# A change to a kernel

A Trainium2 kernel in raw Bass. Each change is traced through the code before it is run; then its result is given, and at the end why.

## The inputs

From the reference program:

~~~python
D_MODEL = 1024
BATCH = 1
SEQ = 256
DEPTH = 1
DEC_BATCH = 8
DEC_SEQ = 1
PAST_LEN = 2048
PAGE_SIZE = 128
HEAD_DIM = 64
N_HEADS = 8
ATTN_W = N_HEADS * HEAD_DIM
N_IDX_HEADS = 8
IDX_DIM = 64
TOPK_MAX = 256
N_MEM = 256
N_MEM_HEADS = 4
MEM_W = N_MEM_HEADS * HEAD_DIM
CONV_W = 256
CONV_K = 3
N_BRANCH = 3
N_GROUPS = 4
EXPERTS_PER_GROUP = 8
N_EXPERTS = N_GROUPS * EXPERTS_PER_GROUP
TOP_E = 2
D_EXPERT = 256
ROPE_THETA = 10000.0
ALPHA = (2.0 * DEPTH) ** 0.25
BETA = (8.0 * DEPTH) ** -0.25
QBLOCK = 32
LN_EPS = 1e-5
NEG = -1e30
SPLIT_SIZES = (CONV_W, CONV_W, CONV_W, ATTN_W, ATTN_W, ATTN_W,
               N_IDX_HEADS * IDX_DIM, IDX_DIM, N_IDX_HEADS, MEM_W, N_BRANCH * D_MODEL)
D_IN = sum(SPLIT_SIZES)
kernel_name = "hybrid_conv_dsa_mem_hiermoe_step"
~~~

The reference program's inputs, by name, type and shape:

~~~text
x_prompt: float32 [1, 256, 1024]
x_sample: float32 [8, 1, 1024]
mem_prompt: float32 [1, 256, 1024]
cache_k: float32 [1, 160, 128, 8, 64]
cache_v: float32 [1, 160, 128, 8, 64]
cache_k_idx: float32 [1, 160, 128, 64]
state_conv: float32 [1, 8, 2, 256]
cache_mem_k: float32 [1, 8, 256, 4, 64]
cache_mem_v: float32 [1, 8, 256, 4, 64]
page_table: int32 [8, 16]
w_in: float32 [1, 1024, 6216]
b_gate: float32 [1, 3072]
conv_w: float32 [1, 3, 256]
w_br_conv: float32 [1, 256, 1024]
w_br_attn: float32 [1, 512, 1024]
w_br_mem: float32 [1, 256, 1024]
w_o: float32 [1, 1024, 1024]
w_mem_k: float32 [1, 1024, 256]
w_mem_v: float32 [1, 1024, 256]
ln1_g: float32 [1, 1024]
ln1_b: float32 [1, 1024]
w_group: float32 [1, 1024, 4]
b_group: float32 [1, 4]
w_expert: float32 [1, 1024, 32]
b_expert: float32 [1, 32]
w_up: float32 [1, 32, 1024, 512]
w_down: float32 [1, 32, 256, 1024]
ln2_g: float32 [1, 1024]
ln2_b: float32 [1, 1024]
~~~

## The kernel

This version passes the check below. Parts that the changes do not touch are left out, as marked.

~~~python
from contextlib import ExitStack
import concourse.bass as bass
import numpy as np
from concourse import mybir
F32 = mybir.dt.float32
I32 = mybir.dt.int32
U32 = mybir.dt.uint32
ALU = mybir.AluOpType
ACT = mybir.ActivationFunctionType
AX = mybir.AxisListType
D = 1024
KT = D // 128
SEQ, NS = 256, 8
# ... lines 14 to 16 left out
H, HD = 8, 64
NMH = 4
AW = H * HD
U0, CB0, CC0, Q0, K0, V0, QI0, KI0, WI0, QM0, G0 = 0, 256, 512, 768, 1280, 1792, 2304, 2816, 2880, 2888, 3144
DIN = G0 + 3 * D
TOPP = SEQ // 4
# ... lines 23 to 27 left out
NEG = -1e30
DROPPED = -3e38
# ... lines 30 to 35 left out
TOK = SEQ + NS
# ... lines 37 to 43 left out
UPS, WPQ = 4, 6
WIDE = 4096
PAIRS = QUADS // 2
PC = 8 * CAP
XBANK = (6, 7, 5, 3)
EARLY_JOBS, CHUNK6_JOBS = 5, 11
# ... lines 50 to 65 stand in the diff
def const_table():
    p = np.arange(128)
    inv = (10000.0 ** (-np.arange(32) / 32)).astype(np.float32)
# ... lines 69 to 74 left out
    causal = np.zeros((128, 2, SEQ), np.float32)
    for t in range(2):
        causal[:, t] = np.where(np.arange(SEQ)[None, :] <= (p + 128 * t)[:, None], 0.0, NEG)
# ... lines 78 to 101 left out
    where, at = {}, 0
# ... lines 103 to 106 left out
def layer(nc, a, o):
    where, table = const_table()
    nconst = table.shape[1]
    ctx = ExitStack()
    with ctx:
        def sb(name, words, dt=F32):
            return ctx.enter_context(nc.sbuf_tensor(name, [128, words], dt))
        def sem(name):
            return ctx.enter_context(nc.semaphore(name))
        cst = sb("cst", nconst)
        ring = sb("ring", SLOTS * UNIT)
        proj_t = sb("proj", 3 * G0)
# ... lines 119 to 124 left out
        idx_sb = sb("idx", 16, I32)
        page_sb = sb("page", 1, I32)
        cnt_u = sb("cnt_u", 1, U32)
        bank = [ctx.enter_context(nc.psum_tensor(f"bank{i}", [128, 512], F32)) for i in range(8)]
        def c(name):
            at, w = where[name]
            return cst[:, at:at + w]
        ident = c("ident")
        ones = c("ones")
        proj = proj_t[:, :].rearrange("p (t n) -> p t n", t=3)
# ... lines 135 to 139 left out
        convT, attnT, memoT = brT[:, 0:2, :], brT[:, 2:6, :], brT[:, 6:8, :]
        def gate_bank(n):
            return 5 if n % 2 == 0 else 4 if n < 8 else 6
        def slot(n):
# ... lines 144 to 154 left out
        Kg = scB.rearrange("p (i n) -> p i n", n=AW)
# ... lines 156 to 158 left out
        at = 0
# ... lines 160 to 163 left out
        at = 20 * TOK
# ... lines 165 to 177 left out
        def mi(words):
            at = used[0]
# ... lines 180 to 186 left out
        small = mi(64)
        stT = mi(32)
        convw = mi(6)
        wi_s = mi(24)
        stats = mi(64)
# ... lines 192 to 197 left out
        causal = c("causal").rearrange("p (t n) -> p t n", t=2)
        spare = [NT * TOK]
        def sp_(n):
            at = spare[0]
# ... lines 202 to 204 left out
        ssc, sbias, mxs, esum, rsum, mxb, mxw = (sp_(n) for n in (136, 17, 8, 8, 8, 8, 128))
        PB_new, vsb, bg = sp_(80), sp_(128), sp_(24)
        qrep, qmrep = proj[:, 2, 0:512], proj[:, 2, QM0:QM0 + 256]
# ... lines 208 to 210 left out
        P1 = [proj[:, t, QI0:QI0 + 512] for t in range(2)]
        P2 = [proj[:, t, U0:U0 + 512] for t in range(2)]
        knew, vnew = proj[:, 0, Q0:Q0 + 512], proj[:, 1, Q0:Q0 + 512]
        mbias = proj[:, 1, K0:K0 + 384]
        mb = [mbias[:, 0:128], mbias[:, 128:384]]
# ... lines 216 to 219 left out
        T_JOBS = [((lambda k: lambda t: memtok[:, t, 128 * k:128 * k + 128])(k), False, [(memT[:, k, :], 0, 256)])
# ... lines 221 to 232 left out
        def score_bank(n):
            return bank[2 + n] if n < 2 else bank[n % 2]
        def job_bank(n):
            return 2 + n % 2 if EARLY_JOBS <= n < CHUNK6_JOBS else n % 2
        OUT_V = 16 * 6
# ... lines 238 to 259 left out
        g4, b4 = causal[:, 0, :], causal[:, 1, :]
# ... lines 261 to 274 left out
            return (RUN_UNITS - w + NWS - 1) // NWS
        cst_in, x_in, page_in, kidx_in = sem("cst_in"), sem("x_in"), sem("page_in"), sem("kidx_in")
# ... lines 277 to 283 stand in the diff
        xt_ps, xt_sb, xt_sa = sem("xt_ps"), sem("xt_sb"), sem("xt_sa")
        proj_free, gate_ps, act_gate = sem("proj_free"), sem("gate_ps"), sem("act_gate")
        st_ps, st_sb, qr_ps, xr_ready = (sem(n) for n in ("st_ps", "st_sb", "qr_ps", "xr_ready"))
        qr_sb, mk_free = sem("qr_sb"), sem("mk_free")
        rep_ps, rep_sb = sem("rep_ps"), sem("rep_sb")
        kt_ps, kt_sb, ks_ps, ks_sb = sem("kt_ps"), sem("kt_sb"), sem("ks_ps"), sem("ks_sb")
        cnt_sb, cnt_ps = sem("cnt_sb"), sem("cnt_ps")
        comp_in, comp_ps = sem("comp_in"), sem("comp_ps")
# ... lines 292 to 298 stand in the diff
        sa_d, sa_p, sa_a = sem("sa_d"), sem("sa_p"), sem("sa_a")
        br_ps, br_done, att_ready = sem("br_ps"), sem("br_done"), sem("att_ready")
# ... lines 301 to 322 left out
        o_v, o_mem, o_conv = sem("o_v"), sem("o_mem"), sem("o_conv")
        dchain, achain, pchain = sem("dchain"), sem("achain"), sem("pchain")
# ... lines 325 to 329 left out
        def unit_sem(n):
            return unit_in[n % SLOTS1 if n < NU_WO else SLOTS1 + n - NU_WO]
        def unit_loads(n):
            dst = slot(unit_slot(n))
# ... lines 334 to 344 left out
            if n < NU_BR:
                col = G0 + 256 * (n - NU_GATE)
                return [(dst.rearrange("p (k n) -> p k n", k=KT),
                         w_in[:, col:col + 256].rearrange("(k p) n -> p k n", p=128))]
            d2 = dst.rearrange("p (k n) -> p k n", k=2)
# ... lines 350 to 355 left out
        UC = []
        for n in range(NU1):
            UC.append((UC[n - SLOTS1] if SLOTS1 <= n < NU_WO else 0) + 16 * len(unit_loads(n)))
        w_up, w_dn = a["w_up"][0], a["w_down"][0]
        @block.sync
        def _(sp):
            xp = a["x_prompt"][0].rearrange("(t p) n -> p t n", p=128)
            sp.dma_start(xtok[:, 0:2, 0:512], xp[:, :, 0:512]).then_inc(x_in, 16)
            sp.dma_start(xtok[:, 0:2, 512:1024], xp[:, :, 512:1024]).then_inc(x2_in, 16)
            sp.dma_start(xtok[0:NS, 2, :], a["x_sample"].rearrange("b t n -> (b t) n")).then_inc(xs_in, 16)
            for n in range(NU1):
                old = n - SLOTS1
                if 0 <= old < NU_GATE:
                    sp.wait_ge(unit_used, old + 1)
# ... lines 370 to 376 stand in the diff
                e = e0 + 2 * (u % 2)
                at = 2048 * (u // 2) if u < UPS else 0
                s = (w_up if u < UPS else w_dn)[e + j, :, :].rearrange("(p r) n -> p (r n)", p=128)
                sp.dma_start(home[w][j], s[:, at:at + 2048]).then_inc(quad_in[w], 16)
            def expert_unit(w, u, e0):
# ... lines 382 to 387 left out
                if u < UPS:
                    s = w_up[bass.ds(e, 2), :, :].rearrange("j (p r) n -> p j (r n)", p=128)
                    at = 2048 * (u // 2)
                else:
                    s = w_dn[bass.ds(e, 2), :, :].rearrange("j (p r) n -> p j (r n)", p=128)
                    at = 0
                sp.dma_start(d, s[:, :, at:at + 2048]).then_inc(quad_in[w], 16)
# ... lines 395 to 401 left out
            for p, n in enumerate(units):
                w = p % NWS
                if p == 0:
                    sp.wait_ge(sa_p, SA_VALUES)
# ... lines 406 to 450 left out
        def _(pe):
# ... lines 452 to 458 left out
            for half in range(2):
                pe.wait_ge((x_in, x2_in)[half], 16)
# ... lines 461 to 471 left out
            def search_step():
                pe.wait_ge(cnt_sb, step[0] + 1)
                mm(bank[6][:, 0:1], c("block"), small[:, 0:1], start=True, stop=True).then_inc(cnt_ps, 1)
                step[0] += 1
            def chunk(i, then=None):
# ... lines 477 to 480 left out
                for k in range(KT):
# ... lines 482 to 484 left out
                    if k % 4 == 0:
                        pe.wait_ge(unit_sem(n), UC[n])
# ... lines 487 to 556 left out
            def turn_job(n):
                src, samples, _ = T_JOBS[n]
# ... lines 559 to 607 left out
            def sample_max(s, heads):
                pe.wait_ge(sa_d, 6 * s + 1)
                tr(bank[7][0:heads, 0:128], mxs[:, 0:heads]).then_inc(sa_p, 1)
            def sample_spread(s, heads):
                pe.wait_ge(sa_d, 6 * s + 2)
                mm(bank[7][:, 128:128 + heads], mxw[0:heads, :], ident[0:heads, 0:heads], start=True, stop=True)\
                    .then_inc(sa_p, 1)
            def sample_sum(s, heads):
                pe.wait_ge(sa_d, 6 * s + 4)
                mm(bank[7][:, 136:136 + heads], c("block"), esum[:, 0:heads], start=True, stop=True).then_inc(sa_p, 1)
            def sample_values(s, heads, n_i, probs, vals):
# ... lines 619 to 625 left out
                last.then_inc(sa_p, 1)
            def sample_turn(s, heads):
                pe.wait_ge(sa_d, 6 * s + 6)
                tr(bank[7][:, 0:128], vsb).then_inc(sa_p, 1)
# ... lines 630 to 645 left out
            def gate_tile(n, then=None, part=None):
# ... lines 647 to 649 left out
                elif n == 0:
                    pe.wait_ge(qr_sb, 1)
# ... lines 652 to 655 left out
                if n % 2 == 0 and part != 1:
                    pe.wait_ge(unit_sem(u), UC[u])
# ... lines 658 to 676 left out
            mm(bank[7][:, 153:154], c("block"), small[:, 12:13], start=True, stop=True).then_inc(comp_ps, 1)
# ... lines 678 to 680 left out
            mm(bank[7][:, 157:159], c("block"), small[:, 13:15], start=True, stop=True).then_inc(comp_ps, 1)
# ... lines 682 to 698 left out
            def scores(p):
                if p == 0:
# ... lines 701 to 706 stand in the diff
                    for n in (2 * p, 2 * p + 1):
                        h = n if n < NMH else n - NMH
                        q_, k_ = (qmT, mkT) if n < NMH else (qT, kT)
                        p0 = 64 * (n % 2)
                        at, w = keys_of(t, n)
                        last = mm(score_bank(n)[:, at:at + w], q_[p0:p0 + 64, h // 2, 128 * t:128 * t + 128],
                                  k_[p0:p0 + 64, h // 2, 0:w], start=True, stop=True)
                        if t == 1:
# ... lines 715 to 720 stand in the diff
                for j in range(4):
                    last = mm(bank[7][32 * j:32 * j + 32, 384:416], Alo4[:, j, g, :],
                              Ahi4[:, j, g, :], start=(g == 0), stop=(g == NPG - 1))
# ... lines 724 to 730 stand in the diff
            def turn(n):
                pe.wait_ge(at_p, n + 1)
                if n >= 2:
                    pe.wait_ge(at_pt, n - 1)
                for t in range(2):
                    at, w = keys_of(t, n)
                    for kt in range(w // 128):
                        to = 128 * t if kt == 0 else 256 + (128 * t if n < NMH else 0)
                        last = tr(bank[2 + n % 2][:, to:to + 128], P1[n % 2][:, at + 128 * kt:at + 128 * kt + 128])
                last.then_inc(at_t, 1)
            def values(p):
                pe.wait_ge(at_pt, 2 * p + 2)
                if p:
                    pe.wait_ge(at_oe, p)
                for kt in range(2):
                    for n in (2 * p, 2 * p + 1):
                        mem = n < NMH
                        h = n if mem else n - NMH
                        p0 = 64 * (n % 2)
                        v_ = mv_tok[:, kt, HD * h:HD * h + HD] if mem else proj[:, kt, V0 + HD * h:V0 + HD * h + HD]
# ... lines 751 to 753 left out
                        if kt == 1:
                            last.then_inc(at_v, 1)
            gate_tile(14, part=0)
            def branch_tile(j):
                br, n = j // KT, j % KT
                b = bank[5 + j % 2]
                if j < 2:
                    pe.wait_ge(act_gate, NT)
                    pe.wait_ge(at_oe, 2)
                else:
                    pe.wait_ge(br_done, j - 1)
                k0, nk = ((0, 2), (6, 2), (2, 4))[br]
                for k in range(nk):
                    u = NU_BR + (0, 1, 2)[br] + k // 2
                    w2 = slot(unit_slot(u)).rearrange("p (k n) -> p k n", k=2)
                    if n == 0 and k % 2 == 0:
                        pe.wait_ge(unit_sem(u), UC[u])
                    last = mm(b[:, 0:TOK], w2[:, k % 2, 128 * n:128 * n + 128], brT[:, k0 + k, 0:TOK],
                              start=(k == 0), stop=(k == nk - 1))
# ... lines 773 to 802 stand in the diff
            sample_values(1, H, 17, lambda i: PB_past[:, 64 * i:64 * i + 80] if i < 16 else PB_new,
                          lambda i: Vg[:, i, :] if i < 16 else vnew)
            for j in range(10, 13):
                branch_tile(j)
            sample_turn(1, H)
            for j in range(13, 16):
                branch_tile(j)
            def wo(k):
                u = NU_WO + k // 2
                if k % 2 == 0:
                    pe.wait_ge(unit_sem(u), UC[u])
                return slot(unit_slot(u)).rearrange("p (k n) -> p k n", k=2)[:, k % 2, :]
# ... lines 815 to 822 left out
            pe.wait_ge(at_oe, 6)
            for n in range(KT):
                branch_tile(2 * KT + n)
# ... lines 826 to 1160 left out
                mm(bank[4][:, 0:256], ident, ys, start=True, stop=True).then_inc(back_ps, 1)
            pe.wait_ge(q_ready, 1)
            mm(bank[5][:, 0:2], fourth, stats[:, 48:50], start=True, stop=True).then_inc(q_ps, 1)
# ... lines 1164 to 1175 stand in the diff
            for i in range(2):
                act.dma_start(lnrow[8 * i:8 * i + 8, :], a[("ln1_g", "ln1_b")[i]][0].rearrange("(k p) -> k p", p=128))\
# ... lines 1178 to 1184 left out
            for g in range(16):
# ... lines 1186 to 1188 left out
                act.activation(kt4[g % 2], bank[7][:, :], ACT.Copy).then_inc(kt_sb, 1)
# ... lines 1190 to 1193 left out
            def turned(n):
                act.wait_ge(tr_ps, n + 1)
                b = bank[job_bank(n)]
                for dst, lo, hi in T_JOBS[n][2]:
                    last = act.activation(dst, b[:, lo:hi], ACT.Copy)
# ... lines 1199 to 1204 left out
            act.activation(bg, bank[7][:, 288:312], ACT.Copy, scale=0.5).then_inc(st_sb, 1)
            for n in range(EARLY_JOBS, NTA):
                if n == KT + 4:
                    act.wait_ge(o_v, OUT_V)
                turned(n)
                if n == KT + 9:
                    act.wait_ge(qr_ps, 1)
                    act.wait_ge(o_conv, 48)
                    act.activation(qrep, bank[5][:, :], ACT.Copy).then_inc(qr_sb, 1)
# ... lines 1214 to 1218 left out
            def sample_exp(s, heads, n_i):
                act.wait_ge(sa_d, 6 * s + 3)
                act.activation(ssc[:, 0:n_i * heads], ssc[:, 0:n_i * heads], ACT.Exp).then_inc(sa_a, 1)
            act.wait_ge(st_sb, 1)
            def gate_out(n):
                act.wait_ge(gate_ps, n + 1)
                if n == 18:
                    act.wait_ge(idx_ready, 1)
                act.activation(gate[n], bank[gate_bank(n)][:, 0:TOK], ACT.Tanh, bias=bg[:, n:n + 1], scale=0.5)\
                    .then_inc(act_gate, 1)
            gate_out(0)
            turned(NTA)
            turned(NTA + 1)
            for n in range(1, 4):
                gate_out(n)
            sample_exp(0, NMH, 16)
            for n in range(4, 11):
                gate_out(n)
            def index_relu(i):
                act.wait_ge(is_ps, i + 1)
                if i == 0:
                    act.wait_ge(o_mem, 32)
# ... lines 1241 to 1257 stand in the diff
                st = 8 * (n % 2)
                for t in range(2):
                    at, w = keys_of(t, n)
# ... lines 1261 to 1275 stand in the diff
                    act.wait_ge(at_t, n + 1)
                    if n >= 2:
                        act.wait_ge(at_v, n - 1)
                    act.activation(P2[n % 2][:, 0:keys_in(n)], bank[2 + n % 2][:, 0:keys_in(n)], ACT.Copy)\
                        .then_inc(at_pt, 1)
                if p == 0:
                    gate_out(14)
                if p + 1 < PAIRS_H:
                    exps(2 * p + 2)
                    exps(2 * p + 3)
                ahead, behind = PAIR_TILES[p]
                if ahead is not None:
                    gate_out(ahead)
# ... lines 1289 to 1294 stand in the diff
            act.wait_ge(sa_p, SA_VALUES)
            act.dma_start(xres[:, 0:2, :], a["x_prompt"][0].rearrange("(t p) n -> p t n", p=128)).then_inc(xres_in, 16)
# ... lines 1297 to 1304 left out
            act.activation(xres[:, 0:2, :], xres[:, 0:2, :], ACT.Copy, scale=ALPHA).then_inc(xr_ready, 1)
            act.activation(xres[0:NS, 2, :], xres[0:NS, 2, :], ACT.Copy, scale=ALPHA).then_inc(xr_ready, 1)
            for j in range(4):
                for name, dst in (("ln2_g", g4), ("ln2_b", b4)):
                    act.dma_start(dst[32 * j:32 * j + 32, :], a[name][:, 256 * j:256 * j + 256].broadcast_to([32, 256]))\
# ... lines 1310 to 1314 left out
            def h_turned(i, t):
                for half in range(2):
                    act.wait_ge(ht_ps, i + half)
                    act.activation(hT[:, 4 * half:4 * half + 4, 128 * t:128 * t + 128],
                                   bank[5 + half][:, :].rearrange("p (k n) -> p k n", k=4), ACT.Copy).then_inc(ht_sb, 1)
# ... lines 1320 to 1323 left out
            act.activation(hT[:, :, 256:264], bank[7][:, 0:64].rearrange("p (k n) -> p k n", k=KT),
                           ACT.Copy).then_inc(ht_sb, 1)
# ... lines 1326 to 1328 left out
            act.activation(rt[:, 96:132], rt[:, 96:132], ACT.Exp).then_inc(exp_ready, 1)
            def second_gathered(i):
                act.wait_ge(gat_ps, i + 1)
                act.activation(xTe[1][:, 2 * i:2 * i + 2, :].rearrange("p k n -> p (k n)"),
                               bank[7 if i == 2 else 6][:, :], ACT.Copy).then_inc(gat_sb, 1)
            def gathered(pair, half):
                for i in range(2):
                    act.wait_ge(gat_ps, 4 * (pair - 1) + 2 * half + i + 1)
                    k = 4 * half + 2 * i
                    act.activation(xTe[pair % 2][:, k:k + 2, :].rearrange("p k n -> p (k n)"), bank[6 + i][:, :],
                                   ACT.Copy).then_inc(gat_sb, 1)
            def first_gathered(i):
                act.wait_ge(first_ps, 3 + i)
                act.activation(xTe[0][:, 2 * i:2 * i + 2, 128:256],
                               bank[6 + i % 2][:, 0:256].rearrange("p (k n) -> p k n", k=2), ACT.Copy).then_inc(first_sb, 1)
            for b in range(2):
                act.wait_ge(first_ps, b + 1)
                act.activation(xTe[0][:, 4 * b:4 * b + 4, 0:128],
                               bank[6 + b][:, :].rearrange("p (k n) -> p k n", k=4), ACT.Copy).then_inc(first_sb, 1)
            for q in range(QUADS):
                act.wait_ge(used_w, WPQ * q + UPS)
                act.activation(th, bank[5][:, 0:256], ACT.Tanh, scale=0.5).then_inc(up_th, 1)
                act.wait_ge(gt_ps, q + 1)
                act.activation(GT[q % 2][:, 0:264], bank[7][:, 0:264], ACT.Copy).then_inc(gt_sb, 1)
# ... lines 1353 to 1359 left out
                act.activation(hT2.rearrange("p f n -> p (f n)"), bank[5][:, 0:256], ACT.Copy).then_inc(ht2_sb, 1)
# ... lines 1361 to 1363 left out
                act.activation(Ysb[:, 0:512], bank[6][:, :], ACT.Copy).then_inc(y_act, 1)
# ... lines 1365 to 1370 left out
            def more(it):
# ... lines 1372 to 1375 left out
                act.activation(GT[0][:, 0:264], bank[5][:, 0:264], ACT.Copy).then_inc(more_xe, 1)
                act.wait_ge(used_w, WPQ * QUADS + WPQ * it + UPS)
                act.activation(th, bank[5][:, 0:256], ACT.Tanh, scale=0.5).then_inc(more_th, 1)
                act.wait_ge(more_ht, it + 1)
                act.activation(hT2.rearrange("p f n -> p (f n)"), bank[5][:, 0:256], ACT.Copy).then_inc(more_hts, 1)
                act.wait_ge(used_w, WPQ * QUADS + WPQ * it + WPQ)
                act.activation(Ysb[:, 0:512], bank[6][:, :], ACT.Copy)
                act.activation(Ysb[:, 512:1024], bank[7][:, :], ACT.Copy).then_inc(more_y, 1)
# ... lines 1384 to 1393 left out
            for dh in range(2):
                act.activation(y3[:, 1, 512 * dh:512 * dh + 512], bank[2 + dh][:, :], ACT.Identity,
                               bias=stats[:, 54:55], scale=stats[:, 41:42]).then_inc(n1_done, 1)
# ... lines 1397 to 1405 left out
        def _(pool):
            pool.dma_start(page_sb[:, :], a["page_table"].rearrange("b (g o) -> (b g) o", o=1)).then_inc(page_in, 16)
            pool.wait_ge(page_in, 16)
            pool.wait_ge(unit_sem(1), UC[1])
            pool.indirect_dma_start(kidx.rearrange("p j d -> p (j d)"), None,
                                    a["cache_k_idx"][0].rearrange("g j d -> g (j d)"),
                                    bass.IndirectOffsetOnAxis(ap=page_sb[:, 0:1], axis=0)).then_inc(kidx_in, 16)
# ... lines 1413 to 1415 left out
            pool.dma_start(tiles(o["kidx_prompt"]), proj[:, 0:2, KI0:KI0 + HD]).then_inc(o_v, 16)
            pool.dma_start(o["kidx_sample"], proj[0:NS, 2, KI0:KI0 + HD]).then_inc(o_v, 16)
            pool.wait_ge(proj_free, 4)
            pool.dma_start(tiles(o["k_prompt"]), proj[:, 0:2, K0:K0 + AW]).then_inc(o_v, 16)
            pool.dma_start(o["k_sample"], proj[0:NS, 2, K0:K0 + AW]).then_inc(o_v, 16)
            pool.wait_ge(proj_free, 5)
            pool.dma_start(tiles(o["v_prompt"]), proj[:, 0:2, V0:V0 + AW]).then_inc(o_v, 16)
            pool.dma_start(o["v_sample"], proj[0:NS, 2, V0:V0 + AW]).then_inc(o_v, 16)
# ... lines 1424 to 1429 left out
            pool.memset(knew, 0.0).then_inc(new_zero, 1)
            pool.memset(vnew, 0.0).then_inc(new_zero, 1)
            pool.wait_ge(new_zero, 2)
            pool.dma_start(knew[0:128:16, :], proj[0:NS, 2, K0:K0 + AW]).then_inc(knew_in, 16)
            pool.dma_start(vnew[0:128:16, :], proj[0:NS, 2, V0:V0 + AW]).then_inc(knew_in, 16)
            pool.wait_ge(mk_free, 1)
            pool.dma_start(tiles(o["memk_prompt"]), mk_tok).then_inc(o_mem, 16)
            pool.dma_start(tiles(o["memv_prompt"]), mv_tok).then_inc(o_mem, 16)
# ... lines 1438 to 1457 stand in the diff
            pool.wait_ge(o_conv, 48)
            pool.wait_ge(o_mem, 32)
# ... lines 1460 to 1470 left out
        def _(dve):
            V = nc.vector
            counts = {}
            def link(ins, s=dchain):
                counts[s.name] = counts.get(s.name, 0) + 1
                ins.then_inc(s, 1)
                dve.wait_ge(s, counts[s.name])
            def tt(out, x, y, op, s=dchain):
                link(V.tensor_tensor(out, x, y, op), s)
            def ts(out, x, s1, s2=None, op0=ALU.mult, op1=None, s=dchain):
                if op1 is None:
                    link(V.tensor_scalar(out, x, s1, None, op0), s)
                else:
                    link(V.tensor_scalar(out, x, s1, s2, op0, op1), s)
# ... lines 1485 to 1494 left out
            dve.wait_ge(cst_in, 16)
            cos = c("cos").rearrange("p (t n) -> p t n", t=3)
            sin = c("sin").rearrange("p (t n) -> p t n", t=3)
            def heads_of(ap):
                return ap.rearrange("p (h d) -> p h d", d=HD)
# ... lines 1500 to 1587 left out
            link(V.tensor_copy(score[:, 128:129], small[:, 10:11]))
            def count_ge(src, thr):
                link(V.tensor_scalar(gt, src, thr, 0.0, ALU.is_ge, ALU.add, accum_out=count), cnt_sb)
            other = PAST + 1 - TOPS + 1
            asked = [0]
            def ask():
                if asked[0] == 0:
                    count_ge(score, 0.0)
                else:
                    ts(cand.bitcast(U32), mag.bitcast(U32), 1 << (BITS - asked[0]), None, ALU.bitwise_or)
                    count_ge(sgnd, cand)
                asked[0] += 1
            def take():
                dve.wait_ge(cnt_ps, asked[0])
                total = bank[6][:, 0:1]
                if asked[0] > 1:
                    ts(tb.bitcast(U32), total, need, float(1 << (BITS + 1 - asked[0])), ALU.is_ge, ALU.mult)
                    tt(mag.bitcast(U32), mag.bitcast(U32), tb.bitcast(U32), ALU.bitwise_or)
                    return
                ts(small[:, 11:12], total, float(TOPS), None, ALU.is_ge)
                ts(sgn, small[:, 11:12], 2.0, -1.0, ALU.mult, ALU.add)
                ts(need, small[:, 11:12], float(TOPS - other), float(other), ALU.mult, ALU.add)
                ts(sgnd[:, 0:128], score[:, 0:128], sgn)
# ... lines 1611 to 1625 stand in the diff
                link(V.tensor_reduce(ssc[:, NMH * i:NMH * i + 2 * NMH].rearrange("p (i h) -> p i h", i=2),
                                     k2.rearrange("p i (h d) -> p i h d", d=HD), AX.X, ALU.add))
            def sample_max(heads, n_i, bias):
                s_ = ssc[:, 0:n_i * heads]
                if bias is None:
                    ts(s_, s_, 0.125)
                else:
                    link(V.scalar_tensor_tensor(s_.rearrange("p (i h) -> p i h", h=heads),
                                                s_.rearrange("p (i h) -> p i h", h=heads), 0.125,
                                                bias.unsqueeze(2).broadcast_to([128, n_i, heads]), ALU.mult, ALU.add))
                link(V.tensor_reduce(mxs[:, 0:heads], s_.rearrange("p (i h) -> p h i", h=heads), AX.X, ALU.max), sa_d)
            def sample_spread(s, heads):
                dve.wait_ge(sa_p, 5 * s + 1)
                link(V.tensor_reduce(mxb[0:heads, :], bank[7][0:heads, 0:128].rearrange("p (b l) -> p b l", l=16),
                                     AX.X, ALU.max))
                link(V.tensor_copy(mxw[0:heads, :].rearrange("p (b l) -> p b l", l=16),
                                   mxb[0:heads, :].unsqueeze(2).broadcast_to([heads, NS, 16])), sa_d)
            def sample_shift(s, heads, n_i):
                dve.wait_ge(sa_p, 5 * s + 2)
                s3 = ssc[:, 0:n_i * heads].rearrange("p (i h) -> p i h", h=heads)
                tt(s3, s3, bank[7][:, 128:128 + heads].unsqueeze(1).broadcast_to([128, n_i, heads]), ALU.subtract, sa_d)
# ... lines 1647 to 1650 left out
            def sample_probs(s, heads, n_i, parts):
                dve.wait_ge(sa_p, 5 * s + 3)
# ... lines 1653 to 1660 left out
            def sample_out(s, heads):
                dve.wait_ge(sa_p, 5 * s + 4)
                link(V.tensor_copy(vsb, bank[7][:, 384:512]), sa_d)
            def sample_place(s, heads, dst, end):
                dve.wait_ge(sa_p, 5 * s + 5)
# ... lines 1666 to 1746 left out
            ts(gt, score, thr, None, ALU.is_gt)
            tt(gt[:, 128:129], gt[:, 128:129], last_pg, ALU.mult)
            ts(eq, score, thr, None, ALU.is_equal)
            tt(eq[:, 128:129], eq[:, 128:129], last_pg, ALU.mult)
            link(V.tensor_reduce(small[:, 12:13], gt, AX.X, ALU.add))
            link(V.tensor_tensor_scan(scan, ones, eq, 0.0, ALU.mult, ALU.add), comp_in)
            dve.wait_ge(comp_ps, 1)
            ts(small[:, 7:8], bank[7][:, 153:154], -1.0, float(TOPS), ALU.mult, ALU.add)
            link(V.tensor_copy(small[:, 10:11], bank[7][:, 152:153]))
            ts(scan, scan, small[:, 10:11], small[:, 7:8], ALU.add, ALU.is_le)
            tt(eq, scan, eq, ALU.mult)
            tt(gt, gt, eq, ALU.add)
            link(V.tensor_reduce(small[:, 13:14], gt[:, 0:128], AX.X, ALU.add))
            link(V.tensor_copy(small[:, 14:15], gt[:, 128:129]))
            link(V.tensor_tensor_scan(scan, ones, gt, 0.0, ALU.mult, ALU.add), comp_in)
            dve.wait_ge(comp_ps, 2)
            link(V.tensor_copy(small[:, 40:43], bank[7][:, 156:159]))
            ts(eq, scan, small[:, 40:41], None, ALU.add)
            tt(eq, eq, gt, ALU.mult)
            ts(eq, eq, -1.0, None, ALU.add)
            dve.wait_ge(page_in, 16)
# ... lines 1768 to 1773 stand in the diff
            def paired(x):
                return x.rearrange("p (c g r) -> p c r g", c=4, r=2)
# ... lines 1776 to 1778 left out
            ts(hi_.bitcast(I32), posi, 4, None, ALU.arith_shift_right)
            link(V.tensor_copy(hi_, hi_.bitcast(I32)))
            ts(posi, posi, 15, None, ALU.bitwise_and)
            link(V.tensor_copy(sgnd[:, 0:128], posi))
            io = c("iota")[:, 0:16].unsqueeze(1).broadcast_to([128, 128, 16])
            tt(Ahi, hi_.unsqueeze(2).broadcast_to([128, 128, 16]), io, ALU.is_equal)
# ... lines 1785 to 1828 stand in the diff
                g_ = (gate[n], mT[n], gate[KT + n])[br]
                link(V.scalar_tensor_tensor(g_, g_, 1.0, bank[5 + j % 2][:, 0:TOK], ALU.add, ALU.mult), br_done)
                if br:
# ... lines 1832 to 1891 stand in the diff
            sample_place(1, H, attnT, att_ready)
            for j in range(13, 16):
                merge(j)
            for j in range(16, 24):
                merge(j)
            def ln_stats(x3, t, base):
                m = 128 if t < 2 else NS
                st = stats[0:m, 0:12]
                for i in range(2):
                    link(V.bn_stats(st[:, 6 * i:6 * i + 6], x3[0:m, t, 512 * i:512 * i + 512]))
                link(V.bn_aggr(stats[0:m, 44 + 2 * t:46 + 2 * t], st))
                ts(stats[0:m, 36 + t:37 + t], stats[0:m, 45 + 2 * t:46 + 2 * t], EPS, None, ALU.add, s=var_ready)
# ... lines 1904 to 2109 left out
            with dve.If(most > CAP):
# ... lines 2111 to 2115 left out
                with dve.Fori(0, ROUNDS - 1) as r:
                    dve.wait_ge(more_add, QUADS * r + 1)
                    V.tensor_scalar(posm, posm, float(-CAP), None, ALU.add).then_inc(rnd, 1)
# ... lines 2119 to 2191 left out
~~~

## The check

Each version is built for the chip and then run in the instruction-level simulator with its race detector on. The run must end, and the outputs must be finite and agree with the reference within bounds. A version can fail by a data race, a semaphore race, a deadlock, NaN or inf, wrong values, a read of memory that it has not written, or a refusal by the build. The simulator fills memory that was never written with NaN and refuses most reads of bytes that still belong to an earlier tile. The race detector takes semaphore waits and drains, with what follows from them, as order. Queue order serves between TensorE's matmuls and transposes, except in the row-tile case below; on another engine it does not order a compute instruction's write after an earlier compute instruction's read, whatever the distance. It also counts as data races, when nothing orders them, two engines on one PSUM bank and 32-partition quadrant, reads included; two matmuls from different row tiles of one tiling mode into one bank and quadrant; and two Pool instructions in which different Q7 cores both read or both write the same 16 partitions, the cores being counted from each operand's start partition. A wait on an engine's compute instruction covers its earlier compute instructions. Most reads of SBUF or PSUM bytes last written under another tensor's name are refused, padding included.

## Change 1, to the kernel above

~~~diff
--- before.py
+++ after.py
@@ -50,16 +50,14 @@
 MEM_JOBS = ((0, 0), (0, 0), (11, 14), (14, 17), (17, 20), (20, 23), (23, 25), (25, 26))
 PAIRS_H = 6
 PAIR_TILES = ((15, 16), (17, 18), (19, 20), (21, 22), (23, None), (None, None))
-INDEX_ROUNDS = ((0, 0), (0, 0), (0, 3), (3, 5), (5, 7), (7, 8))
-TOPK_ROUNDS = ((8, 10, 14), (14, 16, 16), (16, 16, 16), (16, 16, 16), (16, 16, 16), (16, 16, 16))
+TOPK_ROUNDS = ((0, 3, 8, 11), (11, 16, 16, 16), (16, 16, 16, 16), (16, 16, 16, 16), (16, 16, 16, 16), (16, 16, 16, 16))
 INDEX_STEPS = ((0, (0, 2, 4, 6)), (0, (1, 3, 5, 7)), (1, (0, 2)), (1, (1, 3)), (1, (4, 6)), (1, (5, 7)))
 def keys_of(t, n):
     return (0, 256) if t == 0 and n < NMH else (0, 128) if t == 0 else (256, 256) if n < NMH else (128, 256)
 def keys_in(n):
     return 512 if n < NMH else 384
-VALUE_GATHERS = ((), range(0, 4), range(4, 8), range(8, 12), range(12, 16), ())
-KEY_DOTS = ((), range(0, 3), range(3, 8), range(8, 13), range(13, 17), ())
-NDOT = 17
+KEY_SUMS = ((), (), ((0, 4),), ((4, 8),), ((8, 13),), ((13, 16), (16, 17)))
+NSUMS = sum(len(x) for x in KEY_SUMS)
 RING6 = (4, 5, 6, 7, 0, 1)
 UNIT = 2048
 BITS = 31
@@ -277,7 +275,7 @@
         id_in, x2_in, xs_in = sem("id_in"), sem("x2_in"), sem("xs_in")
         mem_in, small_in, cmk_in, cmv_in = sem("mem_in"), sem("small_in"), sem("cmk_in"), sem("cmv_in")
         knew_in, vg_in, xres_in, ln_in = (sem(n) for n in ("knew_in", "vg_in", "xres_in", "ln_in"))
-        kg_in = [sem(f"kg_in{i}") for i in range(2)]
+        kg_in = sem("kg_in")
         ln2_in, lnv_in = sem("ln2_in"), sem("lnv_in")
         unit_in = [sem(f"unit_in{i}") for i in range(SLOTS1 + 4)]
         unit_used = sem("unit_used")
@@ -292,7 +290,7 @@
         idx_ready = sem("idx_ready")
         tr_ps, tr_sb = sem("tr_ps"), sem("tr_sb")
         is_ps, is_act, is_dve = sem("is_ps"), sem("is_act"), sem("is_dve")
-        kd_dot = sem("kd_dot")
+        kd_mul, kd_sum = sem("kd_mul"), sem("kd_sum")
         at_s, at_m, at_e, at_p, at_t, at_pt, at_v, at_oe = (sem(n) for n in (
             "at_s", "at_m", "at_e", "at_p", "at_t", "at_pt", "at_v", "at_oe"))
         at_r = sem("at_r")
@@ -370,7 +368,7 @@
                 elif NU_GATE <= old < NU_BR:
                     sp.wait_ge(gate_ps, 2 * (old - NU_GATE) + 2)
                 if n == NU_WO:
-                    sp.wait_ge(kd_dot, NDOT)
+                    sp.wait_ge(kd_sum, NSUMS)
                 for dst, src in unit_loads(n):
                     sp.dma_start(dst, src).then_inc(unit_sem(n), 16)
             def unit_half(w, u, e0, j):
@@ -701,6 +699,8 @@
                     pe.wait_ge(tr_sb, NTJ)
                 elif p == 1:
                     pe.wait_ge(is_act, len(INDEX_STEPS))
+                elif p == 2:
+                    pe.wait_ge(at_e, 4 * p)
                 else:
                     pe.wait_ge(at_m, 2 * p)
                 for t in range(2):
@@ -715,6 +715,7 @@
                             last.then_inc(at_s, 1)
             gate_tile(10)
             index_scores(0)
+            scores(0)
             gate_tile(11)
             pe.wait_ge(comp_in, 4)
             for g in range(NPG):
@@ -724,7 +725,6 @@
             last.then_inc(comp_ps, 1)
             gate_tile(12)
             index_scores(2)
-            scores(0)
             gate_tile(13, part=0)
             index_scores(4)
             gate_tile(13, part=1)
@@ -773,30 +773,30 @@
                 last.then_inc(br_ps, 1)
             for p in range(PAIRS_H):
                 turn(2 * p)
-                turn(2 * p + 1)
                 if p + 1 < PAIRS_H:
                     scores(p + 1)
-                ahead, behind = PAIR_TILES[p]
                 if p == 0:
                     gate_tile(14, part=1)
+                turn(2 * p + 1)
+                ahead, behind = PAIR_TILES[p]
                 if ahead is not None:
                     gate_tile(ahead)
                 if p == PAIRS_H - 1:
                     branch_tile(3)
-                    sample_max(1, H)
                     branch_tile(4)
-                    branch_tile(5)
-                    sample_spread(1, H)
                 values(p)
                 if behind is not None:
                     gate_tile(behind)
                 if p == PAIRS_H - 2:
                     for j in range(3):
                         branch_tile(j)
+            branch_tile(5)
+            sample_max(1, H)
             branch_tile(6)
+            sample_spread(1, H)
             branch_tile(7)
+            branch_tile(8)
             sample_sum(1, H)
-            branch_tile(8)
             branch_tile(9)
             pe.wait_ge(vg_in, 16 * 16)
             pe.wait_ge(knew_in, 32)
@@ -1164,12 +1164,12 @@
         @block.scalar
         def _(act):
             act.dma_start(ident, a["consts"][:, 0:128]).then_inc(id_in, 16)
-            act.wait_ge(x2_in, 16)
-            act.dma_start(cst[:, 128:nconst], a["consts"][:, 128:nconst]).then_inc(cst_in, 16)
             for p in (1, 3):
                 act.wait_ge(xt_ps, p + 1)
                 act.activation(xT[:, 2 * p:2 * p + 2, 0:256],
                                bank[XBANK[p]][:, :].rearrange("p (k n) -> p k n", k=2), ACT.Copy).then_inc(xt_sa, 1)
+            act.wait_ge(unit_sem(0), UC[0])
+            act.dma_start(cst[:, 128:nconst], a["consts"][:, 128:nconst]).then_inc(cst_in, 16)
             act.wait_ge(unit_sem(1), UC[1])
             act.dma_start(state[0:NS, :], a["state_conv"][0].rearrange("b r n -> b (r n)")).then_inc(small_in, 16)
             act.dma_start(brow[0:24, :], a["b_gate"][0].rearrange("(c p) -> c p", p=128)).then_inc(small_in, 16)
@@ -1241,17 +1241,16 @@
                 if i >= 2:
                     act.wait_ge(is_dve, i - 1)
                 act.activation(tmp[:, i % 2, :], bank[i % 2][:, :], ACT.Relu, scale=0.125).then_inc(is_act, 1)
-            index_relu(0)
-            index_relu(1)
-            gate_out(11)
-            gate_out(12)
             def exps(n):
                 act.wait_ge(at_m, n + 1)
+                if n >= 2:
+                    act.wait_ge(at_t, n - 1)
                 st = 8 * (n % 2)
                 for t in range(2):
                     at, w = keys_of(t, n)
                     s = P1[n % 2][:, at:at + w]
-                    act.activation(s, s, ACT.Exp, bias=stats[:, st + t:st + t + 1],
+                    src, scale = (score_bank(n)[:, at:at + w], 0.125) if n < NMH else (s, 1.0)
+                    act.activation(s, src, ACT.Exp, bias=stats[:, st + t:st + t + 1], scale=scale,
                                    accum_out=stats[:, st + 2 + t:st + 3 + t]).then_inc(at_e, 1)
             def normalise(n):
                 act.wait_ge(at_r, n + 1)
@@ -1261,15 +1260,23 @@
                     s = P1[n % 2][:, at:at + w]
                     last = act.activation(s, s, ACT.Copy, scale=stats[:, st + 4 + t:st + 5 + t])
                 last.then_inc(at_p, 1)
+            def head_out(p):
+                act.wait_ge(at_v, 2 * p + 2)
+                dst = memoT[:, p, 0:256] if 2 * p < NMH else attnT[:, p - NMH // 2, 0:256]
+                act.activation(dst, bank[4][:, 0:256], ACT.Copy).then_inc(at_oe, 1)
+            index_relu(0)
+            index_relu(1)
+            gate_out(11)
+            exps(0)
+            gate_out(12)
+            normalise(0)
             index_relu(2)
             index_relu(3)
-            exps(0)
+            exps(1)
             index_relu(4)
-            exps(1)
-            normalise(0)
+            normalise(1)
             gate_out(13)
             index_relu(5)
-            normalise(1)
             act.wait_ge(o_conv, 48)
             for p in range(PAIRS_H):
                 for n in (2 * p, 2 * p + 1):
@@ -1289,6 +1296,7 @@
                 if p + 1 < PAIRS_H:
                     normalise(2 * p + 2)
                     normalise(2 * p + 3)
+                head_out(p)
                 if behind is not None:
                     gate_out(behind)
             sample_exp(1, H, 17)
@@ -1438,20 +1446,29 @@
             pool.wait_ge(idx_ready, 1)
             ck = a["cache_k"][0].rearrange("g j h d -> (g j) (h d)")
             cv = a["cache_v"][0].rearrange("g j h d -> (g j) (h d)")
-            for i in range(16):
-                if i >= 2:
-                    pool.wait_ge(kg_in[i % 2], 16 * (i // 2))
+            def key_gather(i):
                 pool.indirect_dma_start(Kg[:, i, :], None, ck,
-                                        bass.IndirectOffsetOnAxis(ap=idx_sb[:, i:i + 1], axis=0))\
-                    .then_inc(kg_in[i % 2], 16)
-            pool.wait_ge(sa_p, 4)
+                                        bass.IndirectOffsetOnAxis(ap=idx_sb[:, i:i + 1], axis=0)).then_inc(kg_in, 16)
             def value_gather(i):
                 pool.indirect_dma_start(Vg[:, i, :], None, cv,
                                         bass.IndirectOffsetOnAxis(ap=idx_sb[:, i:i + 1], axis=0)).then_inc(vg_in, 16)
-            for p in range(1, PAIRS_H - 1):
-                pool.wait_ge(at_t, 2 * p + 1)
-                for i in VALUE_GATHERS[p]:
-                    value_gather(i)
+            def key_product(i):
+                row = Kg[:, i, :] if i < 16 else knew
+                pool.tensor_tensor(row, row, qrep, ALU.mult).then_inc(kd_mul, 1)
+            for i in range(16):
+                key_gather(i)
+            pool.wait_ge(sa_p, 4)
+            value_gather(0)
+            value_gather(1)
+            pool.wait_ge(qr_sb, 1)
+            pool.wait_ge(knew_in, 32)
+            pool.wait_ge(kg_in, 16 * 16)
+            for i in range(17):
+                key_product(i)
+                if i % 2 == 1 and 2 + i // 2 < 9:
+                    value_gather(2 + i // 2)
+            for i in range(9, 16):
+                value_gather(i)
             pool.wait_ge(m_ready, KT)
             pool.memset(h3[:, 2, :], 0.0).then_inc(pad_h, 1)
             pool.wait_ge(o_v, 16 * 6)
@@ -1611,15 +1628,12 @@
                 tt(small[:, 7:8], small[:, 7:8], sgn, ALU.mult)
                 tt(sgnd[:, 128:129], small[:, 7:8], small[:, 9:10], ALU.add)
                 link(V.memset(mag, 0.0))
-            def key_dot(i):
-                if i == 0:
-                    dve.wait_ge(kg_in[0], 16 * 8)
-                    dve.wait_ge(kg_in[1], 16 * 8)
-                    dve.wait_ge(knew_in, 32)
-                    dve.wait_ge(qr_sb, 1)
-                row = Kg[:, i, :] if i < 16 else knew
-                tt(row, row, qrep, ALU.mult)
-                link(V.tensor_reduce(ssc[:, H * i:H * i + H], heads_of(row), AX.X, ALU.add), kd_dot)
+            def key_sum(i0, i1):
+                dve.wait_ge(kd_mul, i1)
+                n = i1 - i0
+                rows = Kg[:, i0:i1, :] if i0 < 16 else knew.unsqueeze(1)
+                link(V.tensor_reduce(ssc[:, H * i0:H * i1].rearrange("p (i h) -> p i h", i=n),
+                                     rows.rearrange("p i (h d) -> p i h d", d=HD), AX.X, ALU.add), kd_sum)
             def mem_dots(i):
                 k2 = cmem[0][:, i:i + 2, :]
                 tt(k2, k2, qmrep.unsqueeze(1).broadcast_to([128, 2, 256]), ALU.mult)
@@ -1768,6 +1782,37 @@
             link(V.tensor_copy(small[:, 44:45], page_sb[:, 0:1]))
             ts(small[:, 44:45], small[:, 44:45], float(PAGE))
             link(V.tensor_scalar(gt[:, 0:128], c("iota"), small[:, 44:45], None, ALU.add), comp_in)
+            ts(sbias[:, 0:16], c("slot"), small[:, 41:42], NEG, ALU.is_ge, ALU.mult)
+            tt(small[:, 45:46], small[:, 42:43], c("first"), ALU.mult)
+            ts(sbias[:, 16:17], small[:, 45:46], -NEG, NEG, ALU.mult, ALU.add)
+            dve.wait_ge(o_v, OUT_V)
+            ts(wi_s[:, 0:16].rearrange("p (t h) -> p t h", t=2), proj[:, 0:2, WI0:WI0 + 8], float(8 ** -0.5))
+            def topk_round(i):
+                t, r = i // (TOPP // 8), i % (TOPP // 8)
+                link(V.max(stats[:, 24:32], mb[t]))
+                link(V.match_replace(mb[t], stats[:, 24:32], mb[t], DROPPED))
+                if r == TOPP // 8 - 1:
+                    ts(mb[t], mb[t], DROPPED / 1.5, NEG, ALU.is_gt, ALU.mult)
+                    tt(mb[t], mb[t], causal[:, t, 0:128 * (t + 1)], ALU.add)
+            def softmax(n):
+                dve.wait_ge(at_s, n + 1)
+                st = stats[:, 8 * (n % 2):8 * (n % 2) + 8]
+                if n < NMH:
+                    link(V.tensor_reduce(st[:, 0:2], score_bank(n)[:, :].rearrange("p (t n) -> p t n", t=2),
+                                         AX.X, ALU.max, negate=True))
+                    ts(st[:, 0:2], st[:, 0:2], 0.125, s=at_m)
+                    return
+                s = P1[n % 2][:, 0:keys_in(n)]
+                dve.wait_ge(at_t, n - 1)
+                link(V.scalar_tensor_tensor(s, score_bank(n)[:, 0:384], 0.125, mbias, ALU.mult, ALU.add))
+                for t in range(2):
+                    at, w = keys_of(t, n)
+                    link(V.tensor_reduce(st[:, t:t + 1], s[:, at:at + w], AX.X, ALU.max, negate=True),
+                         at_m if t else dchain)
+            def inverse(n):
+                dve.wait_ge(at_e, 2 * n + 2)
+                st = stats[:, 8 * (n % 2):8 * (n % 2) + 8]
+                link(V.reciprocal(st[:, 4:6], st[:, 2:4]), at_r)
             dve.wait_ge(comp_ps, 3)
             posi = sgnd[:, 0:128].bitcast(I32)
             hi_ = score[:, 0:128]
@@ -1785,44 +1830,11 @@
             tt(Alo, sgnd[:, 0:128].unsqueeze(2).broadcast_to([128, 128, 16]), io, ALU.is_equal)
             link(V.tensor_copy(paired(scan[:, 0:128]), straight(bank[7][:, 256:384])))
             tt(Alo, Alo, scan[:, 0:128].unsqueeze(2).broadcast_to([128, 128, 16]), ALU.mult, comp_in)
+            softmax(0)
             dve.wait_ge(comp_ps, 4)
             ts(scan[:, 0:16], bank[7][:, 384:400], c("even"))
             link(V.scalar_tensor_tensor(scan[:, 16:32], bank[7][:, 400:416], c("odd"), scan[:, 0:16], ALU.mult, ALU.add))
             link(V.tensor_copy(idx_sb[:, :], scan[:, 16:32]), idx_ready)
-            ts(sbias[:, 0:16], c("slot"), small[:, 41:42], NEG, ALU.is_ge, ALU.mult)
-            tt(small[:, 45:46], small[:, 42:43], c("first"), ALU.mult)
-            ts(sbias[:, 16:17], small[:, 45:46], -NEG, NEG, ALU.mult, ALU.add)
-            dve.wait_ge(o_v, OUT_V)
-            ts(wi_s[:, 0:16].rearrange("p (t h) -> p t h", t=2), proj[:, 0:2, WI0:WI0 + 8], float(8 ** -0.5))
-            def topk_round(i):
-                t, r = i // (TOPP // 8), i % (TOPP // 8)
-                link(V.max(stats[:, 24:32], mb[t]))
-                link(V.match_replace(mb[t], stats[:, 24:32], mb[t], DROPPED))
-                if r == TOPP // 8 - 1:
-                    ts(mb[t], mb[t], DROPPED / 1.5, NEG, ALU.is_gt, ALU.mult)
-                    tt(mb[t], mb[t], causal[:, t, 0:128 * (t + 1)], ALU.add)
-            def softmax(n):
-                dve.wait_ge(at_s, n + 1)
-                s = P1[n % 2][:, 0:keys_in(n)]
-                if n >= 2:
-                    dve.wait_ge(at_t, n - 1)
-                st = stats[:, 8 * (n % 2):8 * (n % 2) + 8]
-                if n < NMH:
-                    ts(s, score_bank(n)[:, :], 0.125)
-                else:
-                    link(V.scalar_tensor_tensor(s, score_bank(n)[:, 0:384], 0.125, mbias, ALU.mult, ALU.add))
-                for t in range(2):
-                    at, w = keys_of(t, n)
-                    link(V.tensor_reduce(st[:, t:t + 1], s[:, at:at + w], AX.X, ALU.max, negate=True),
-                         at_m if t else dchain)
-            def inverse(n):
-                dve.wait_ge(at_e, 2 * n + 2)
-                st = stats[:, 8 * (n % 2):8 * (n % 2) + 8]
-                link(V.reciprocal(st[:, 4:6], st[:, 2:4]), at_r)
-            def head_out(p):
-                dve.wait_ge(at_v, 2 * p + 2)
-                dst = memoT[:, p, 0:256] if 2 * p < NMH else attnT[:, p - NMH // 2, 0:256]
-                link(V.tensor_copy(dst, bank[4][:, 0:256]), at_oe)
             def merge(j):
                 br, n = j // KT, j % KT
                 dve.wait_ge(br_ps, j + 1)
@@ -1832,60 +1844,55 @@
                     tt(mT[n], mT[n], gate[(br - 1) * KT + n], ALU.add, m_ready if br == 2 else dchain)
             for i, (t, heads) in enumerate(INDEX_STEPS):
                 w = 128 * (t + 1)
-                for r in range(*INDEX_ROUNDS[i]):
-                    topk_round(r)
                 dve.wait_ge(is_act, i + 1)
                 for j, h in enumerate(heads):
                     link(V.scalar_tensor_tensor(
                         mb[t], tmp[:, i % 2, w * j:w * j + w], wi_s[:, 8 * t + h:8 * t + h + 1],
                         causal[:, t, 0:w] if h == 0 else mb[t], ALU.mult, ALU.add),
                         is_dve if h == heads[-1] else dchain)
-                if i == 2:
-                    softmax(0)
+                if i == 1:
+                    inverse(0)
+                    softmax(1)
                 if i == 3:
-                    softmax(1)
-                if i == 4:
-                    inverse(0)
-                if i == 5:
                     inverse(1)
             for p in range(PAIRS_H):
-                r0, r1, r2 = TOPK_ROUNDS[p]
+                r0, r1, r2, r3 = TOPK_ROUNDS[p]
                 for i in range(r0, r1):
                     topk_round(i)
                 if p + 1 < PAIRS_H:
                     softmax(2 * p + 2)
                     softmax(2 * p + 3)
-                dots = list(KEY_DOTS[p])
-                if p + 1 < PAIRS_H:
-                    for i in dots[0:1]:
-                        key_dot(i)
-                    inverse(2 * p + 2)
-                    inverse(2 * p + 3)
                     for i in range(r1, r2):
                         topk_round(i)
-                    for i in dots[1:3]:
-                        key_dot(i)
-                    head_out(p)
-                    for i in dots[3:]:
-                        key_dot(i)
+                    inverse(2 * p + 2)
+                    if p == PAIRS_H - 2:
+                        for i0, i1 in KEY_SUMS[p]:
+                            key_sum(i0, i1)
+                    inverse(2 * p + 3)
+                    for i in range(r2, r3):
+                        topk_round(i)
+                    if p < PAIRS_H - 2:
+                        for i0, i1 in KEY_SUMS[p]:
+                            key_sum(i0, i1)
                 if p == PAIRS_H - 2:
                     dve.wait_ge(act_gate, NT)
                     merge(0)
                     merge(1)
+            merge(2)
+            for i0, i1 in KEY_SUMS[PAIRS_H - 1]:
+                key_sum(i0, i1)
+            merge(3)
             sample_max(H, 17, sbias)
-            merge(2)
-            merge(3)
+            merge(4)
             sample_spread(1, H)
-            merge(4)
+            merge(5)
+            merge(6)
             sample_shift(1, H, 17)
-            merge(5)
-            head_out(PAIRS_H - 1)
+            merge(7)
             sample_sum(1, H, 17)
-            merge(6)
-            merge(7)
+            merge(8)
             sample_probs(1, H, 17, [(PB_past, 0, 16), (PB_new, 16, 17)])
-            for j in range(8, 10):
-                merge(j)
+            merge(9)
             sample_out(1, H)
             for j in range(10, 13):
                 merge(j)
~~~

### Trace

1. Hunks in order.
 - Tables: `INDEX_ROUNDS` goes, `TOPK_ROUNDS` becomes four-wide, and `KEY_SUMS`/`NSUMS` replace the gather and dot tables.
 - `kg_in` becomes one semaphore. `kd_dot` becomes `kd_mul` and `kd_sum`. SP waits on `kd_sum` before `NU_WO`.
 - PE: `scores(2)` waits on `at_e`, `scores(0)` is earlier, `turn(2p+1)` follows `scores(p+1)`, and the sample-1 stages move among the branch tiles.
 - ACT: the constant load moves, `exps` reads PSUM for n < 4, and `head_out` arrives with bank 4.
 - Pool: gathers are unthrottled and products of `Kg`/`knew` with `qrep` are new.
 - DVE: `key_sum`, a PSUM-only `softmax` for memory heads, an earlier `softmax(0)`, and a new tail order.

2. Tables. `NSUMS` = 0+0+1+1+1+2 = 5. `key_sum` runs (0,4), (4,8), (8,13), then (13,16) and (16,17), which gives five increments of `kd_sum`. Top-k rounds are 0-2, 3-7 and 8-10 at p=0, then 11-15 at p=1 before `softmax(4)`, the first reader of `mbias`. All 16 rounds come after all six index steps, so neither half is ranked too early.

3. Memory softmax arithmetic. `tensor_reduce(... negate=True)` over bank halves 0:256 and 256:512 gives minus the maximum. The `ts` by 0.125 signals `at_m`, and ACT computes exp(0.125·s − 0.125·max). The halves equal `keys_of` for n < 4. The reduce and the ACT read each take one PSUM input, which is legal. P1 is fully written by the two exps before `normalise`.

4. Can `exps(2)` overwrite P1[0] under `turn(0)`? DVE no longer waits on `at_t` for n=2,3, but ACT now has `act.wait_ge(at_t, n - 1)`: 1 for n=2, 2 for n=3. For n ≥ 4 DVE still waits on `at_t`. At n=0 the old qi bytes were read by transposes, and `scores(0)` waits on `tr_sb, NTJ`, followed by `at_s` and `at_m`. Closed.

5. Can `softmax(2)` overwrite stats 0:2 while `exps(0)` reads its bias? It waits on `at_s` 3. `scores(1)` waited on `is_act` 6, and `index_relu(5)` follows both first exps and both normalises on ACT. A wait on a compute instruction covers earlier compute instructions of that engine, so the bias, accumulators and reciprocals of slots 0 and 1 are finished.

6. PSUM banks. Scores 0 to 3 sit in banks 2, 3, 0, 1. DVE reduces first and ACT reads after `at_m`. `scores(2)` rewrites banks 0 and 1 after `at_e` 8, four heads with two increments each. From p=3, `at_m` 2p suffices, since only DVE reads those scores. `turn(0)` writes bank 2 after `at_p` 1, hence after both readers. Bank 4 is guarded by `at_v` into `head_out` and `at_oe` back into `values`. The collision rule is met by semaphores.

7. Does the front end deadlock?
 - DVE signals the fourth `comp_in`, runs `softmax(0)`, then waits on `comp_ps` 4. PE has issued `scores(0)` before its `comp_in` wait, and `tr_sb` depends on earlier ACT work.
 - ACT does relu 0 and 1, gate 11, `exps(0)` and gate 12. `normalise(0)` needs `inverse(0)` at step i=1, which needs only `is_act` 2 and `at_e` 2.
 - Relu 2 and 3 need `is_dve` 1 and 2; `exps(1)` needs `softmax(1)` at i=1.
 - `inverse(1)` at i=3 needs `at_e` 4, available before `normalise(1)`. Gate 13 part 1 follows the last index scores, whose bank 1 relu 3 has freed. No cycle.

8. Loop, p=0: PE runs turn 0, scores 1, gate 14, turn 1, gate 15, values 0. ACT copies P2 for 0 and 1, then gate 14, exps 2 and 3, gate 15, normalise 2 and 3, `head_out(0)`. `exps(3)` needs `at_t` 2, already issued. At p=1, `scores(2)` needs `at_e` 8, which p=0 of ACT supplies; `softmax(5)` needs `at_t` 4, and `turn(3)` needs `at_p` 4 from the previous trip. At p=4, branch 0 needs `act_gate` 24, given by `gate_out(23)` before `head_out(4)`. `values(5)` needs `at_oe` 5, from that `head_out`.

9. Tail.
 - Branch 4 needs `br_done` 3 (merge 2), and branch 5 needs 4 (merge 3). DVE's key sums between them depend only on Pool. `sample_max` follows branch 5 with `sa_d` 7.
 - Branch 6 needs merge 4, spread needs `sa_d` 8, branch 7 needs merge 5, branch 8 needs merge 6.
 - `sample_sum` needs `sa_d` 10, after merge 7 on DVE, whose branch 7 is already issued. Merge 8 has branch 8. Branch 9 needs merge 7, and merge 9 follows. This drains.

10. Pool. Products wait on `qr_sb`, `knew_in` 32 and `kg_in` 256, the full sum of 16 gathers, so no intermediate count is trusted. Operands are FP32 SBUF, legal for GpSimd, and every instruction spans all 128 partitions with the same core mapping. DVE waits on `kd_mul` i1 up to 17. SP's `kd_sum` 5 follows transitively. Value gathers are 0-1, 2-8 and 9-15, sixteen in all.

11. Do the removed `at_t` waits expose `Vg`? Its placement is in left-out lines. The retained `sa_p` 4 covers the completed sample-0 values, and the printed lines show no other owner. More gathers are outstanding now; their descriptor use cannot be formed here.

12. Constant load. ACT's `xt_ps` waits depend on PE and `ident`, which is loaded before. `unit_sem(0)` is raised by SP's unconditional first load, so DVE's `cst_in` arrives. Is the wait racy against unit SLOTS1 on the same semaphore? That load waits on `unit_used`, which follows unit 0's full count. The threshold is therefore already met by unit 0's own increments.

13. `key_sum` shapes: input [128,n,8,64], output [128,n,8]; `knew.unsqueeze(1)` gives n=1 and ssc columns 128:136. The moved `sbias` and `wi_s` lines keep their `o_v` wait, and small columns 41-42 are copied beforehand.

14. Forecast: no fault follows from the printed lines. The riskiest new access is ACT's direct read of the score banks, closed by `at_m` before it and by `pe.wait_ge(at_e, 4 * p)` after it. Remaining doubt lies in the hidden placement of `Vg`.

Verdict before the run: it passes the check (chance of passing: 80 in 100).

### Result

The version passed the check. It also gave the right result on a Trainium2 chip.

## Why change 1 passed

A near version failed with a data race:

~~~text
PsumBankConflict: PSUM bank conflict (core 0): DVE READ(bank5) and the earlier PE WRITE(bank5) both use PSUM bank 5, partitions 0-31, and nothing orders them: the earlier instruction is PE instruction #1041 and engine DVE is only synchronized with PE instructions through #1036.
Prior Instruction I-1613 :  PE Matmult out=[dt.float32@bank5_set:[[512, 128], [1, 264]]] in=[dt.float32@work_set+5664:[[7680, 128], [1, 264]], dt.float32@ring_set+1792:[[24576, 128], [1, 128]]] start_tensor_calc=False stop_tensor_calc=True tile_size=(128, 128) tile_position=(0, 0)  update:S[br_ps]++1
[cut]
~~~

From that version to this one:

~~~diff
--- before.py
+++ after.py
@@ -796,8 +796,6 @@
             sample_spread(1, H)
             branch_tile(7)
-            branch_tile(6)
-            branch_tile(7)
+            branch_tile(8)
             sample_sum(1, H)
-            branch_tile(8)
             branch_tile(9)
             pe.wait_ge(vg_in, 16 * 16)
@@ -1887,13 +1885,13 @@
             sample_max(H, 17, sbias)
             merge(4)
+            sample_spread(1, H)
             merge(5)
-            sample_spread(1, H)
             merge(6)
             sample_shift(1, H, 17)
+            merge(7)
             sample_sum(1, H, 17)
-            merge(7)
+            merge(8)
             sample_probs(1, H, 17, [(PB_past, 0, 16), (PB_new, 16, 17)])
-            for j in range(8, 10):
-                merge(j)
+            merge(9)
             sample_out(1, H)
             for j in range(10, 13):
~~~

The easiest place to break is the reshuffled tail. `merge(j)` waits for `br_ps` to reach `j + 1`, and each `branch_tile` adds one. The count therefore names tile j only if each tile is issued once and in order. Here branches 5, 6, 7, 8 and 9 each appear once, with the sample stages between them. `pe.wait_ge(br_done, j - 1)` keeps tile j off its bank until merge j-2 has finished with it.

The near version issued `branch_tile(6)` and `branch_tile(7)` a second time. The repeated tile 6 waits only for `br_done` 5, which `merge(4)` supplies. It can write bank 5 while `merge(6)`, released by `br_ps` 7 from the first tile 6, reads it.

The message fits. The operand `ring_set+1792` equals 1024 + 128·6, the second k half of n = 6 in slot 0. `stop_tensor_calc=True` with the `br_ps` update marks a tile's last matmul. The reader is likely `merge(6)`, since the message does not name it. The repeats would also shift later counts, so `merge(8)`'s `br_ps` 9 would be met by the repeated tile 6 (not run).

The deciding rule is the checker's ban on unordered use of one bank and quadrant by two engines. The message reports it, and the Trainium skill's PSUM page calls such a collision a hardware error.

The trace in hindsight. The forecast was right. Step 9 decided the tail: branch 8 needs `br_done` 7, the merges 0 to 6, and branch 9 needs 8, the merges 0 to 7. It checked that side but not the `br_ps` count; the printed order satisfies it. The final step put the greatest risk at the score banks, where `at_m` and `at_e` 8 do hold.

Step 4's remark on old `qi` readers and step 11's on the placement of `Vg` rest partly on left-out lines. The pass shows no checker fault in either, and the chip run gave the right result. Step 11's doubt about outstanding gathers is settled only for that run.

To carry over. When tiles that bump a shared counter are moved among other stages, list every issue of each tile and check both directions: that count j + 1 can only mean tile j, and that the write-back guard names the last reader of that bank.
